# Opening of layer 0: adaptive-modulation columns from single-column matmuls, and a new interleaving of weight splits, norm and first projections

A Trainium2 kernel in Tile, reviewed for correctness before it was run.

## The reference

~~~python
import jax, jax.numpy as jnp
from jax import lax
import numpy as np
D_MODEL = 1024
BATCH = 1
SEQ = 512
DEPTH = 2
RET_HEADS = 4
RET_DK = 128
RET_DV = 256
RET_QK = RET_HEADS * RET_DK
RET_V = RET_HEADS * RET_DV
ROPE_BASE = 10000.0
MAX_POS_OFFSET = 1024
LRU_WIDTH = D_MODEL
LRU_BLOCKS = 16
LRU_BLOCK = LRU_WIDTH // LRU_BLOCKS
LRU_C = 8.0
CONV_W = 4
MLSTM_HEADS = 4
MLSTM_WIDTH = D_MODEL
MLSTM_DH = MLSTM_WIDTH // MLSTM_HEADS
QKV_BLOCK = 4
CHUNK = 64
D_FF = 4 * D_MODEL
N_BRANCH = 3
EPS = 1e-6
IN_SPLITS = (RET_QK, RET_QK, RET_V, RET_V,
             LRU_WIDTH, LRU_WIDTH,
             MLSTM_WIDTH, MLSTM_WIDTH,
             N_BRANCH * D_MODEL)
D_IN = int(sum(IN_SPLITS))
IN_OFFSETS = tuple(int(v) for v in np.cumsum(IN_SPLITS)[:-1])
kernel_name = "hybrid_retention_rglru_mlstm_trunk"
def rms_norm(x, gain):
    xf = x.astype(jnp.float32)
    xf = xf * lax.rsqrt(jnp.mean(xf * xf, axis=-1, keepdims=True) + EPS)
    return xf.astype(x.dtype) * gain
def head_rms_norm(xh):
    xf = xh.astype(jnp.float32)
    xf = xf * lax.rsqrt(jnp.mean(xf * xf, axis=-1, keepdims=True) + EPS)
    return xf.astype(xh.dtype)
def causal_depthwise_conv(x, w, b):
    S = x.shape[1]
    xp = jnp.pad(x, ((0, 0), (CONV_W - 1, 0), (0, 0)))
    y = b
    for k in range(CONV_W):
        y = y + w[k] * xp[:, k:k + S]
    return y
def block_diag_linear(x, w):
    B, S, _ = x.shape
    nb, bs, bo = w.shape
    return jnp.einsum('bsnd,nde->bsne', x.reshape(B, S, nb, bs), w).reshape(B, S, nb * bo)
def rotary(x, positions):
    half = x.shape[-1] // 2
    inv_freq = ROPE_BASE ** (-jnp.arange(half, dtype=jnp.float32) / half)
    ang = positions.astype(jnp.float32)[..., None] * inv_freq
    cos = jnp.cos(ang)[:, :, None, :].astype(x.dtype)
    sin = jnp.sin(ang)[:, :, None, :].astype(x.dtype)
    x1, x2 = x[..., :half], x[..., half:]
    return jnp.concatenate([x1 * cos - x2 * sin, x1 * sin + x2 * cos], axis=-1)
def to_chunks(x):
    B, S, H, d = x.shape
    return x.reshape(B, S // CHUNK, CHUNK, H, d).transpose(1, 0, 3, 2, 4)
def gate_to_chunks(g):
    B, S, H = g.shape
    return g.reshape(B, S // CHUNK, CHUNK, H).transpose(1,0, 3, 2)
def from_chunks(y):
    N, B, H, C, d = y.shape
    return y.transpose(1, 0, 3, 2, 4).reshape(B, N * C, H, d)
def chunked_retention(q, k, v):
    dtype = v.dtype
    q, k, v = q.astype(jnp.float32), k.astype(jnp.float32) * RET_DK ** -0.5, v.astype(jnp.float32)
    B = q.shape[0]
    log_gamma = jnp.log1p(-jnp.exp2(-5.0 - jnp.arange(RET_HEADS, dtype=jnp.float32)))
    pos = jnp.arange(CHUNK, dtype=jnp.float32)
    diff = pos[:, None] - pos[None, :]
    causal = diff >= 0
    decay_intra = jnp.where(causal, jnp.exp(log_gamma[:, None, None] * jnp.where(causal, diff, 0.0)), 0.0)
    decay_q = jnp.exp(log_gamma[:, None] * (pos + 1.0))[:, :, None]
    decay_k = jnp.exp(log_gamma[:, None] * (CHUNK - 1.0 - pos))[:, :, None]
    decay_chunk = jnp.exp(log_gamma * CHUNK)[:, None, None]
    def step(state, qkv):
        qc, kc, vc = qkv
        scores = jnp.einsum('bhid,bhjd->bhij', qc, kc) * decay_intra
        out = (jnp.einsum('bhij,bhje->bhie', scores, vc)
               + jnp.einsum('bhid,bhde->bhie', qc * decay_q, state))
        state = decay_chunk * state + jnp.einsum('bhjd,bhje->bhde', kc * decay_k, vc)
        return state, out
    state0 = jnp.zeros((B, RET_HEADS, RET_DK, RET_DV), jnp.float32)
    _, out = lax.scan(step, state0, (to_chunks(q), to_chunks(k), to_chunks(v)))
    return from_chunks(out).astype(dtype)
def rg_lru(x, w_r, b_r, w_i, b_i, lam):
    dtype = x.dtype
    xf = x.astype(jnp.float32)
    r = jax.nn.sigmoid(block_diag_linear(xf, w_r.astype(jnp.float32)) + b_r)
    i = jax.nn.sigmoid(block_diag_linear(xf, w_i.astype(jnp.float32)) + b_i)
    log_a = -LRU_C * r * jax.nn.softplus(-lam.astype(jnp.float32))
    a = jnp.exp(log_a)
    u = jnp.sqrt(-jnp.expm1(2.0 * log_a)) * (i * xf)
    def combine(left, right):
        a1, b1 = left
        a2, b2 = right
        return a1 * a2, a2 * b1 + b2
    _, h = lax.associative_scan(combine, (a, u), axis=1)
    return h.astype(dtype)
def chunked_mlstm(q, k, v, i_pre, f_pre):
    dtype = v.dtype
    q, k, v = q.astype(jnp.float32), k.astype(jnp.float32) * MLSTM_DH ** -0.5, v.astype(jnp.float32)
    i_pre = i_pre.astype(jnp.float32)
    log_f = jax.nn.log_sigmoid(f_pre.astype(jnp.float32))
    B = q.shape[0]
    causal = jnp.tril(jnp.ones((CHUNK, CHUNK), dtype=bool))
    def step(carry, inp):
        C_s, n_s, m_s = carry
        qc, kc, vc, ic, lfc = inp
        b = jnp.cumsum(lfc, axis=-1)
        D = jnp.where(causal, b[..., :, None] - b[..., None, :] + ic[..., None, :], -jnp.inf)
        inter = b + m_s[..., None]
        m_t = jnp.maximum(inter, jnp.max(D, axis=-1))
        w_inter = jnp.exp(inter - m_t)
        s = jnp.einsum('bhid,bhjd->bhij', qc, kc) * jnp.exp(D - m_t[..., None])
        num = (jnp.einsum('bhij,bhje->bhie', s, vc)
               + w_inter[..., None] * jnp.einsum('bhid,bhde->bhie', qc, C_s))
        den = jnp.sum(s, axis=-1) + w_inter * jnp.einsum('bhid,bhd->bhi', qc, n_s)
        h = num / jnp.maximum(jnp.abs(den), jnp.exp(-m_t))[..., None]
        b_last = b[..., -1]
        m_new = m_t[..., -1]
        w_k = jnp.exp(b_last[..., None] - b + ic - m_new[..., None])
        decay = jnp.exp(b_last + m_s - m_new)
        C_new = decay[..., None, None] * C_s + jnp.einsum('bhjd,bhje->bhde', kc * w_k[..., None], vc)
        n_new = decay[..., None] * n_s + jnp.einsum('bhjd,bhj->bhd', kc, w_k)
        return (C_new, n_new, m_new), h
    carry0 = (jnp.zeros((B, MLSTM_HEADS, MLSTM_DH, MLSTM_DH), jnp.float32),
              jnp.zeros((B, MLSTM_HEADS, MLSTM_DH), jnp.float32),
              jnp.zeros((B, MLSTM_HEADS), jnp.float32))
    _, h = lax.scan(step, carry0, (to_chunks(q), to_chunks(k), to_chunks(v),
                                   gate_to_chunks(i_pre), gate_to_chunks(log_f)))
    return from_chunks(h).astype(dtype)
def hybrid_mixer(h, positions, w_in, lru_conv_w, lru_conv_b, lru_w_r, lru_b_r, lru_w_i, lru_b_i,
                 lru_lambda, m_conv_w, m_conv_b, m_w_q, m_w_k, m_w_v, m_w_if, m_b_if, m_norm,
                 w_br_ret, w_br_lru, w_br_mlstm, w_out):
    B, S, _ = h.shape
    proj = h @ w_in
    rq, rk, rv, rg, lx, ly, mx, mo, gate_pre = jnp.split(proj, IN_OFFSETS, axis=-1)
    q = rotary(rq.reshape(B, S, RET_HEADS, RET_DK), positions)
    k = rotary(rk.reshape(B, S, RET_HEADS, RET_DK), positions)
    v = rv.reshape(B, S, RET_HEADS, RET_DV)
    ret = head_rms_norm(chunked_retention(q, k, v)).reshape(B, S, RET_V) * jax.nn.silu(rg)
    xl = causal_depthwise_conv(lx, lru_conv_w, lru_conv_b)
    lru = rg_lru(xl, lru_w_r, lru_b_r, lru_w_i, lru_b_i, lru_lambda) * jax.nn.gelu(ly)
    xc = jax.nn.silu(causal_depthwise_conv(mx, m_conv_w, m_conv_b))
    mq = block_diag_linear(xc, m_w_q)
    mk = block_diag_linear(xc, m_w_k)
    mv = block_diag_linear(mx, m_w_v)
    if_pre = jnp.concatenate([mq, mk, mv], axis=-1) @ m_w_if + m_b_if
    i_pre, f_pre = jnp.split(if_pre, 2, axis=-1)
    hm = chunked_mlstm(mq.reshape(B, S, MLSTM_HEADS, MLSTM_DH), mk.reshape(B, S, MLSTM_HEADS, MLSTM_DH),
                       mv.reshape(B, S, MLSTM_HEADS, MLSTM_DH), i_pre, f_pre)
    hm = jax.nn.sigmoid(mo) * hm.reshape(B, S, MLSTM_WIDTH)
    mls = head_rms_norm(hm.reshape(B, S, MLSTM_HEADS, MLSTM_DH)).reshape(B, S, MLSTM_WIDTH) * m_norm
    g_ret, g_lru, g_mls = jnp.split(jax.nn.sigmoid(gate_pre), N_BRANCH, axis=-1)
    merged = g_ret * (ret @ w_br_ret) + g_lru * (lru @ w_br_lru) + g_mls * (mls @ w_br_mlstm)
    return merged @ w_out
def squared_relu_mlp(h, w1, w2):
    return jnp.square(jax.nn.relu(h @ w1)) @ w2
def setup_inputs(seed: int = 0) -> dict:
    key = jax.random.key(seed)
    ks = iter(jax.random.split(key, 40))
    def nrm(shape, scale):
        return scale * jax.random.normal(next(ks), shape, jnp.float32)
    L, D, H = DEPTH, D_MODEL, MLSTM_HEADS
    x = nrm((BATCH, SEQ, D), 1.0)
    c = nrm((BATCH, D), 1.0)
    offset = jax.random.randint(next(ks), (BATCH, 1), 0, MAX_POS_OFFSET, dtype=jnp.int32)
    positions = offset + jnp.arange(SEQ, dtype=jnp.int32)[None, :]
    w_ada = nrm((L, D, 6 * D), 0.5 * D ** -0.5)
    b_ada = nrm((L, 6 * D), 0.02)
    norm_mix = 1.0 + nrm((L, D), 0.02)
    norm_mlp = 1.0 + nrm((L, D), 0.02)
    w_in = nrm((L, D, D_IN), D ** -0.5)
    lru_conv_w = nrm((L, CONV_W, LRU_WIDTH), CONV_W ** -0.5)
    lru_conv_b = nrm((L, LRU_WIDTH), 0.02)
    lru_w_r = nrm((L, LRU_BLOCKS, LRU_BLOCK, LRU_BLOCK), LRU_BLOCK ** -0.5)
    lru_b_r = nrm((L, LRU_WIDTH), 0.1)
    lru_w_i = nrm((L, LRU_BLOCKS, LRU_BLOCK, LRU_BLOCK), LRU_BLOCK ** -0.5)
    lru_b_i = nrm((L, LRU_WIDTH), 0.1)
    a_pow_c = jax.random.uniform(next(ks), (L, LRU_WIDTH), jnp.float32, 0.9, 0.999)
    a_base = a_pow_c ** (1.0 / LRU_C)
    lru_lambda = jnp.log(a_base) - jnp.log1p(-a_base)
    m_conv_w = nrm((L, CONV_W, MLSTM_WIDTH), CONV_W ** -0.5)
    m_conv_b = nrm((L, MLSTM_WIDTH), 0.02)
    nqb = MLSTM_WIDTH // QKV_BLOCK
    m_w_q = nrm((L, nqb, QKV_BLOCK, QKV_BLOCK), QKV_BLOCK ** -0.5)
    m_w_k = nrm((L, nqb, QKV_BLOCK, QKV_BLOCK), QKV_BLOCK ** -0.5)
    m_w_v = nrm((L, nqb, QKV_BLOCK, QKV_BLOCK), QKV_BLOCK ** -0.5)
    m_w_if = nrm((L, 3 * MLSTM_WIDTH, 2 * H), (3 * MLSTM_WIDTH) ** -0.5)
    m_b_if = jnp.concatenate([nrm((L, H), 0.1),
                              jnp.linspace(3.0, 6.0, H, dtype=jnp.float32)[None, :] + nrm((L, H), 0.1)], axis=-1)
    m_norm = 1.0 + nrm((L, MLSTM_WIDTH), 0.02)
    w_br_ret = nrm((L, RET_V, D), RET_V ** -0.5)
    w_br_lru = nrm((L, LRU_WIDTH, D), LRU_WIDTH ** -0.5)
    w_br_mlstm = nrm((L, MLSTM_WIDTH, D), MLSTM_WIDTH ** -0.5)
    w_out = nrm((L, D, D), D ** -0.5)
    w_ff1 = nrm((L, D, D_FF), D ** -0.5)
    w_ff2 = nrm((L, D_FF, D), D_FF ** -0.5)
    final_norm = 1.0 + nrm((D,), 0.02)
    return {"x": x, "c": c, "positions": positions, "w_ada": w_ada, "b_ada": b_ada,
            "norm_mix": norm_mix, "norm_mlp": norm_mlp, "w_in": w_in,
            "lru_conv_w": lru_conv_w, "lru_conv_b": lru_conv_b, "lru_w_r": lru_w_r, "lru_b_r": lru_b_r,
            "lru_w_i": lru_w_i, "lru_b_i": lru_b_i, "lru_lambda": lru_lambda,
            "m_conv_w": m_conv_w, "m_conv_b": m_conv_b, "m_w_q": m_w_q, "m_w_k": m_w_k, "m_w_v": m_w_v,
            "m_w_if": m_w_if, "m_b_if": m_b_if, "m_norm": m_norm,
            "w_br_ret": w_br_ret, "w_br_lru": w_br_lru, "w_br_mlstm": w_br_mlstm, "w_out": w_out,
            "w_ff1": w_ff1, "w_ff2": w_ff2, "final_norm": final_norm}
def reference(x, c, positions, w_ada, b_ada, norm_mix, norm_mlp, w_in,
              lru_conv_w, lru_conv_b, lru_w_r, lru_b_r, lru_w_i, lru_b_i, lru_lambda,
              m_conv_w, m_conv_b, m_w_q, m_w_k, m_w_v, m_w_if, m_b_if, m_norm,
              w_br_ret, w_br_lru, w_br_mlstm, w_out, w_ff1, w_ff2, final_norm):
    cond = jax.nn.silu(c)
    for l in range(DEPTH):
        mod = (cond @ w_ada[l] + b_ada[l])[:, None, :]
        sh1, sc1, g1, sh2, sc2, g2 = jnp.split(mod, 6, axis=-1)
        h = rms_norm(x, norm_mix[l]) * (1.0 + sc1) + sh1
        x = x + g1 * hybrid_mixer(h, positions, w_in[l], lru_conv_w[l], lru_conv_b[l], lru_w_r[l], lru_b_r[l],
                                  lru_w_i[l], lru_b_i[l], lru_lambda[l], m_conv_w[l], m_conv_b[l],
                                  m_w_q[l], m_w_k[l], m_w_v[l], m_w_if[l], m_b_if[l], m_norm[l],
                                  w_br_ret[l], w_br_lru[l], w_br_mlstm[l], w_out[l])
        h = rms_norm(x, norm_mlp[l]) * (1.0 + sc2) + sh2
        x = x + g2 * squared_relu_mlp(h, w_ff1[l], w_ff2[l])
    return rms_norm(x, final_norm)
_drawn_inputs = setup_inputs
def setup_inputs(seed=0):
    import zlib
    import numpy as np
    out = dict(_drawn_inputs(seed))
    spreads = {}
    factors = {'norm_mix': 4.342,
     'norm_mlp': 4.416,
     'lru_conv_b': 3.419,
     'lru_b_r': 8.0,
     'lru_b_i': 5.053,
     'm_conv_b': 6.931,
     'm_norm': 25.952,
     'final_norm': 7.721}
    for name, (base, spread) in spreads.items():
        noise = np.random.default_rng([zlib.crc32(name.encode()), seed]).standard_normal(out[name].shape)
        drawn = base * np.exp(spread * noise) if base else spread * noise
        out[name] = __import__('jax').numpy.asarray(drawn.astype(out[name].dtype))
    for name, factor in factors.items():
        out[name] = (out[name] * factor).astype(out[name].dtype)
    return out
~~~

## The kernel before

This version passed the check below.

Parts that the change does not touch are left out, as marked.

~~~python
import math
from contextlib import ExitStack
import numpy as np
import concourse.bass as bass
import concourse.tile as tile
from concourse import mybir
F32 = mybir.dt.float32
F32R = mybir.dt.float32r
I32 = mybir.dt.int32
AF = mybir.ActivationFunctionType
ALU = mybir.AluOpType
P = 128
ALL, HALVES = slice(0, 512), (slice(0, 256), slice(256, 512))
D = 1024
S = 512
KT = D // P
H = 4
EPS = 1e-6
RET_DK = 128
FF_GROUPS = 4
C_NMIX, C_NMLP, C_BADA = 0, 8, 16
C_LCW, C_LCB, C_LBR, C_LBI, C_LAM = 64, 96, 104, 112, 120
C_MCW, C_MCB, C_MNORM = 128, 160, 168
N_PAR = 176
K_ID, K_SELG, K_FREQ, K_SIGN = 0, 128, 192, 193
N_CONST = 194
ADA_ORDER = (
# ... lines 28 to 32 left out
BLOCKS = ((0, 512, 0), (128, 384, 512), (256, 256, 896), (256, 256, 1152))
SW = 1408
M_ORDER = ("mmmmmoommmoo", "mmmommommmoo")
T_RQ, T_RK, T_RV, T_RG, T_LX, T_LY, T_MX, T_MO, T_GATE = 0, 4, 8, 16, 24, 32, 40, 48, 56
class Trunk:
    def __init__(self, ctx, tc, t, out):
        self.tc, self.nc, self.t, self.out = tc, tc.nc, t, out
        self.depth = t["w_in"].shape[0]
        self.sb = ctx.enter_context(tc.tile_pool(name="sb", bufs=1))
        self.pp = ctx.enter_context(tc.tile_pool(name="ps", bufs=1, space=bass.MemoryType.PSUM))
        self.n = 0
    def tile(self, shape, dt, tag, bufs):
        self.n += 1
        return self.sb.tile(shape, dt, tag=tag, bufs=bufs, name=f"{tag}_{self.n}")
    def tmp(self, w=S, p=P, dt=F32):
        return self.tile([P, S], dt, "t", 6)[:p, :w]
    def big(self, dt):
        return self.tile([P, S], dt, "big", 16)
    def psum(self):
        self.n += 1
        return self.pp.tile([P, S], F32, tag="acc", bufs=8, name=f"acc_{self.n}")
# ... lines 54 to 64 left out
    def split(self, hi, lo, src, eng=None):
        self.act(hi, src, AF.Copy)
        self.tt(lo, src, hi.bitcast(F32), ALU.subtract, eng)
    def plan_units(self):
        t, units = self.t, []
        for l in range(self.depth):
            w = t["w_in"][l]
# ... lines 72 to 83 left out
            for s in seq:
                if isinstance(s, int):
                    units.append(w[s])
                else:
                    gates = [w[T_GATE + s[1] * KT + n] for n in range(KT)]
                    units.append(gates[0])
                    for n in range(KT):
                        units += gates[n + 1 : n + 2] + [t["w_br"][l, s[1], n]]
            units += [w[T_GATE + KT + n] for n in range(KT)]
            units += [t["w_br"][l, 1, n] for n in range(KT)]
            units += [t["w_out"][l, n] for n in range(KT)]
            for g in range(FF_GROUPS):
                units += [t["w_ff1"][l, g * KT + n] for n in range(KT)]
                units += [t["w_ff2"][l, g, n] for n in range(KT)]
        self.units = units
        self.split_engine = None
        self.n_dma = self.n_split = self.n_used = 0
        self.raw, self.parts = {}, {}
    def load_raw(self, src, w=KT * P):
        raw = self.tile([P, KT * P], F32, "raw", 3)
        self.nc.sync.dma_start(raw[:, :w], src)
        return raw
    def w_ahead(self, dma, parts):
        end = len(self.units)
        while self.n_dma < min(self.n_used + dma, end):
            self.raw[self.n_dma] = self.load_raw(self.units[self.n_dma])
            self.n_dma += 1
        while self.n_split < min(self.n_used + parts, end):
            self.split_next(self.tile([P, KT * P], F32R, "wh", 3), self.tile([P, KT * P], F32R, "wl", 3))
    def split_next(self, wh, wl):
        self.split(wh, wl, self.raw.pop(self.n_split), self.split_engine)
        self.parts[self.n_split] = (wh, wl)
        self.n_split += 1
    def next_w(self, count=1):
        self.n_used += count
        self.w_ahead(3, 2)
        return self.take_w(count)
    def take_w(self, count):
        return [self.parts.pop(self.n_used - count + i) for i in range(count)]
    def later(self, units, f):
        self.due.append([units, f])
    def step(self, count=1):
        for _ in range(count):
            now = [d for d in self.due if d[0] <= 1]
            self.due = [d for d in self.due if d[0] > 1]
# ... lines 129 to 133 left out
            if self.fill_every and self.fill_at >= self.fill_every and self.filler:
                self.fill_at = 0
                self.filler.pop(0)()
    def mm3(self, ps, wh, wl, xh, xl, first, last):
        mm = self.nc.tensor.matmul
        mm(ps, lhsT=wh, rhs=xh, start=first, stop=False)
        mm(ps, lhsT=wh, rhs=xl, start=False, stop=False)
        mm(ps, lhsT=wl, rhs=xh, start=False, stop=last)
    def project(self, hs):
        (w,) = self.next_w()
# ... lines 144 to 148 left out
        return ps
    def unit_products(self, ps, w, hs, ks, cols):
        for k in ks:
            wh, wl = (a[:, k * P : (k + 1) * P] for a in w)
            self.mm3(ps[:, cols], wh, wl, hs[k][0][:, cols], hs[k][1][:, cols], k == 0, k == KT - 1)
    def update_x(self, hs, gate, follow):
# ... lines 155 to 158 left out
        for n in range(5):
            update(n, self.project(hs), ALL)
        ws = self.next_w(3)
        pss = [self.psum() for _ in range(3)]
        late = None
        for h, cols in enumerate(HALVES):
            for i in range(3):
                self.unit_products(pss[i], ws[i], hs, range(KT), cols)
                update(5 + i, pss[i], cols)
                if late:
                    late()
# ... lines 170 to 172 left out
    def first_units(self, hs_half, late):
        ws = self.next_w(3)
        pss = [self.psum() for _ in range(3)]
        lag = (0, 0, 2)
        hs = None
        for h, cols in enumerate(HALVES):
            hs = hs_half(h)
            for k in range(KT + max(lag)):
                for i in range(3):
                    if 0 <= k - lag[i] < KT:
                        self.unit_products(pss[i], ws[i], hs, (k - lag[i],), cols)
                if k == 1 and late:
                    late()
                    late = None
        self.step(3)
        return hs, pss
    def total(self, ps, src, first=True, last=True):
        mm = self.nc.tensor.matmul
        mm(ps, lhsT=self.ones_r, rhs=src[0], start=first, stop=False)
        mm(ps, lhsT=self.ones_r, rhs=src[1], start=False, stop=last)
    def setup(self):
        nc, t = self.nc, self.t
        one = lambda shape, dt, tag: self.tile(shape, dt, tag, 1)
# ... lines 196 to 198 left out
        nc.sync.dma_start(self.kc, t["consts"])
        self.par = []
        for l in range(self.depth):
            p = one([P, N_PAR], F32, f"par{l}")
            nc.sync.dma_start(p, t["par"][l])
            self.par.append(p)
        self.x = [one([P, S], F32, f"x{k}") for k in range(KT)]
        for k in range(KT):
# ... lines 207 to 209 left out
        self.ident = self.kc[:, K_ID : K_ID + P]
        self.ones = one([P, P], F32, "ones")
        nc.gpsimd.memset(self.ones, 1.0)
        self.ones_r = one([P, P], F32R, "ones_r")
        nc.vector.tensor_copy(self.ones_r, self.ones)
        self.selb = one([P, H * P], F32R, "selb")
        selb = self.tile([P, S], F32, "mg", KT)
        nc.sync.dma_start(selb, t["selb"])
        nc.vector.tensor_copy(self.selb, selb)
        self.eps = one([P, 1], F32, "eps")
        nc.gpsimd.memset(self.eps, EPS)
        self.eps4 = one([P, 1], F32, "eps4")
        nc.gpsimd.memset(self.eps4, 4 * EPS)
        c = self.gcols[:, 8:16]
        self.cond = one([P, KT], F32, "cond")
        th = one([P, KT], F32, "cond_t")
        self.act(th, c, AF.Tanh, scale=0.5)
        self.ts(th, th, 1.0, 0.5, ALU.add, ALU.mult)
        self.tt(self.cond, th, c, ALU.mult)
        self.mod = [one([P, 48], F32, f"mod{l}") for l in range(self.depth)]
        self.gsc = [one([P, 2 * KT], F32, f"gsc{l}") for l in range(self.depth)]
        self.ghalf = [one([P, KT], F32, f"gh{l}") for l in range(self.depth)]
        self.cols = one([P, self.depth * 4 * KT], F32, "cols")
    def small_params(self):
        nc = self.nc
        L = self.depth
        W = L * KT
# ... lines 237 to 243 left out
        pw = self.tile([P, W], I32, "spi", 1)
        for l in range(L):
            p = self.par[l]
            self.ts(self.bias_r[l], p[:, C_LBR : C_LBR + KT], 0.5, None, ALU.mult)
            self.ts(self.bias_i[l], p[:, C_LBI : C_LBI + KT], 0.5, None, ALU.mult)
# ... lines 249 to 276 left out
    def rotary_angles(self):
        nc = self.nc
        self.cos = self.tile([P, S], F32, "cos", 1)
        self.sin = self.tile([P, S], F32, "sin", 1)
        ang, k, m = self.sin, self.cos, self.tmp()
        positions = k.bitcast(I32)
        nc.sync.dma_start(positions, self.t["positions"])
        pool = nc.gpsimd
        pool.tensor_copy(ang, positions)
        pool.tensor_scalar(ang, ang, self.kc[:, K_FREQ : K_FREQ + 1], None, op0=ALU.mult)
        magic = 12582912.0
        pool.tensor_scalar(k, ang, 1 / (2 * math.pi), magic, op0=ALU.mult, op1=ALU.add)
        pool.tensor_scalar(k, k, magic, None, op0=ALU.subtract)
        c1 = 6.28125
        c2 = float(np.float32(np.round((2 * math.pi - c1) * 2.0**22) / 2.0**22))
        c3 = float(np.float32(2 * math.pi - c1 - c2))
        for c in (c1, c2, c3):
            pool.tensor_scalar(m, k, c, None, op0=ALU.mult)
            pool.tensor_tensor(ang, ang, m, op=ALU.subtract)
        lim = 3.1415925
        pool.tensor_scalar(ang, ang, lim, -lim, op0=ALU.min, op1=ALU.max)
    def rotary_tables(self):
        pool, ang, k = self.nc.gpsimd, self.sin, self.tmp()
        self.act(k, ang, AF.Sin, scale=0.5)
        self.act(self.sin, ang, AF.Sin)
        self.act(k, k, AF.Square)
        pool.tensor_scalar(self.cos, k, -2.0, 1.0, op0=ALU.mult, op1=ALU.add)
        pool.tensor_scalar(self.sin, self.sin, self.kc[:, K_SIGN : K_SIGN + 1], None, op0=ALU.mult)
    def ada_unit(self, l, c, i):
        if i == 0:
            self.ada_acc = self.tile([P, S], F32, "ada", 1)
        acc = self.ada_acc
        raw = self.load_raw(self.t["w_ada"][l, c, i])
        for k in range(2):
            w, s = raw[:, k * S : (k + 1) * S], self.cond[:, 2 * i + k : 2 * i + k + 1]
            if i + k == 0:
                self.ts(acc, w, s, None, ALU.mult)
            else:
                self.stt(acc, w, s, acc, ALU.mult, ALU.add)
        if i == 3:
            parts = self.tmp(dt=F32R), self.tmp(dt=F32R)
            self.split(*parts, acc)
            self.later(2, lambda: self.ada_close(l, 4 * c, parts))
    def ada_load(self, l, c, tag="qk"):
        out = []
        for k in range(KT):
            raw = self.tile([P, S], F32, tag, 16 if tag == "big" else 8)
            self.nc.sync.dma_start(raw, self.t["w_ada"][l, c, k // 2, :, (k % 2) * S : (k % 2 + 1) * S])
            out.append(raw)
        return out
    def ada_mixed(self, raws, on_pe):
        acc = self.tile([P, S], F32, "mo", 4)
        for k in range(on_pe, KT):
            if k == on_pe:
                self.ts(acc, raws[k], self.cond[:, k : k + 1], None, ALU.mult)
            else:
                self.stt(acc, raws[k], self.cond[:, k : k + 1], acc, ALU.mult, ALU.add)
        ps = self.psum()
        for k in range(on_pe):
            self.nc.tensor.matmul(ps, lhsT=self.cond_rep[k], rhs=raws[k], start=k == 0, stop=False)
        self.nc.tensor.matmul(ps, lhsT=self.ones, rhs=acc, start=False, stop=True)
        return ps
    def ada_close(self, l, i, parts):
        ps = self.psum()
        self.total(ps, parts)
        self.ada_columns(l, i, ps)
    def ada_columns(self, l, i, ps):
        nc = self.nc
        d = self.tmp()
        ident = self.ident.unsqueeze(1).broadcast_to([P, 4, P])
        self.tt(d.rearrange("p (a b) -> p a b", a=4), ps.rearrange("p (a b) -> p a b", a=4), ident, ALU.mult)
        mod = self.mod[l][:, i : i + 4]
        nc.vector.tensor_reduce(mod, d.rearrange("p (a b) -> p a b", a=4), axis=mybir.AxisListType.X, op=ALU.add)
        self.tt(mod, mod, self.par[l][:, C_BADA + i : C_BADA + i + 4], ALU.add)
        which = ADA_ORDER[i][0]
        if which == 2:
            k = ADA_ORDER[i][1]
            self.ts(self.ghalf[l][:, k : k + 4], mod, 0.5, None, ALU.mult)
        elif which != 5:
            k = ADA_ORDER[i][1]
            second = which == 3
            gain = self.par[l][:, (C_NMLP if second else C_NMIX) + k :][:, :2]
            dst = self.gsc[l][:, (KT if second else 0) + k :][:, :2]
            sc = mod.rearrange("p (a b) -> p a b", b=2)[:, :, 1]
            self.stt(dst, sc, 1.0, gain, ALU.add, ALU.mult)
    def shift_col(self, l, second, k):
        i = ADA_ORDER.index((3 if second else 0, k))
        return self.mod[l][:, i : i + 1]
    def gate2_col(self, l, k):
        i = ADA_ORDER.index((5, k))
        return self.mod[l][:, i : i + 1]
    def square_sum(self, k, cols=ALL):
        if cols.start == 0:
            self.sq_tiles[k] = self.tile([P, S], F32, "sq", 1) if k == 0 else self.tmp()
        sq = self.sq_tiles[k][:, cols]
        self.act(sq, self.x[k][:, cols], AF.Square)
        if 0 < k < KT - 1:
            acc = self.sq_tiles[0][:, cols]
            self.tt(acc, acc, sq, ALU.add)
            if k == KT - 2:
                self.act(sq[:, :1], sq[:, :1], AF.Sqrt)
    def row_scale(self, cols=ALL):
        if cols.start == 0:
            self.rstd = self.tile([P, S], F32, "hm", 2)
        ps = self.psum()[:, cols]
        mm = self.nc.tensor.matmul
        mm(ps, lhsT=self.ones, rhs=self.sq_tiles[0][:, cols], start=True, stop=False)
        mm(ps, lhsT=self.ones, rhs=self.sq_tiles[KT - 1][:, cols], start=False, stop=True)
        r = self.rstd[:, cols]
        self.act(r, ps, AF.Sqrt, scale=1.0 / D, bias=self.eps)
        self.nc.vector.reciprocal(r, r)
    def modulate(self, l, second, k, cols=ALL):
        if cols.start == 0:
            self.h_now[k] = self.tile([P, S], F32R, "hh", KT), self.tile([P, S], F32R, "hl", KT)
        hh, hl = (a[:, cols] for a in self.h_now[k])
        g = self.gsc[l][:, (KT if second else 0) + k :][:, :1]
        sh = self.shift_col(l, second, k)
        t = self.tmp()[:, cols]
        self.stt(t, self.x[k][:, cols], g, self.rstd[:, cols], ALU.mult, ALU.mult)
        self.act(hh, t, AF.Identity, bias=sh)
        self.stt(hl, t, sh, hh.bitcast(F32), ALU.add, ALU.subtract)
        return self.h_now[k]
    def modulated(self, l, second, late):
        def half(h):
            return [self.modulate(l, second, k, HALVES[h]) for k in range(KT)]
        return self.first_units(half, late)
    def norm_half(self, h):
        return lambda: self.row_scale(HALVES[h])
    def first_modulated(self):
        count = 3
        self.split_engine = self.nc.gpsimd
        raws = [self.ada_load(0, 0)]
        self.w_ahead(1, 0)
        raws.append(self.ada_load(0, 1, "big"))
        self.w_ahead(2, 1)
        raws.append(self.ada_load(0, 2, "big"))
        self.w_ahead(3, 2)
        raws.append(self.ada_load(0, 3))
        on_pe = (4, 4, 4, 3)
        rep = self.tile([P, S], F32, "mo", 4)
        self.cond_rep = [rep[:, k * P : (k + 1) * P] for k in range(4)]
        for k, r in enumerate(self.cond_rep):
            self.act(r, self.ones, AF.Copy, scale=self.cond[:, k : k + 1])
        self.row_scale()
        self.w_ahead(3, 3)
        self.n_used = count
        ws = self.take_w(count)
        self.w_ahead(2, 0)
        for tags in (("vh", "vl"), ("sh", "sl")):
            n = KT * P if tags[0] == "vh" else SW
            self.split_next(*(self.tile([P, n], F32R, tag, 1)[:, : KT * P] for tag in tags))
        self.n_used += 2
        ws += self.take_w(2)
        pss = [self.psum() for _ in range(5)]
        hs = []
        for c in range(4):
            self.ada_columns(0, 4 * c, self.ada_mixed(raws[c], on_pe[c]))
            for k in (2 * c, 2 * c + 1):
                hs.append(self.modulate(0, False, k))
            if c:
                for k in (2 * c - 2, 2 * c - 1):
                    for i in range(3):
                        self.unit_products(pss[i], ws[i], hs, (k,), ALL)
        self.unit_products(pss[3], ws[3], hs, range(6), ALL)
        for i in range(4):
            self.unit_products(pss[i], ws[i], hs, (6, 7), ALL)
        self.unit_products(pss[4], ws[4], hs, range(KT), ALL)
        self.split_engine = None
        self.w_ahead(3, 2)
        return hs, pss
    def gate_weights(self, l):
        nc = self.nc
        w = self.tmp()
        nc.sync.dma_start(w[:, :224], self.t["w_qkv_c"][l])
        f = self.tile([P, KT * P], F32, "raw", 3)[:, :768]
        nc.sync.dma_start(f, self.t["w_if"][l])
        a = self.tmp(192)
        for c in range(3):
            fv = f[:, c * 256 : (c + 1) * 256].rearrange("p (t g e) -> p t g e", t=KT, g=8)
            wv = w[:, c * 32 : (c + 1) * 32].rearrange("p (t e) -> p t e", t=KT)
            wv = wv.unsqueeze(2).broadcast_to([P, KT, 8, 4])
            self.tt(fv, fv, wv, ALU.mult)
            nc.vector.tensor_reduce(a[:, c * 64 : (c + 1) * 64], f[:, c * 256 : (c + 1) * 256].rearrange("p (o e) -> p o e", e=4), axis=mybir.AxisListType.X, op=ALU.add)
        kv = w[:, 96:224].rearrange("p (t d e) -> p t d e", t=KT, d=4)
        wv = w[:, :32].rearrange("p (t e) -> p t e", t=KT).unsqueeze(2).broadcast_to([P, KT, 4, 4])
        self.tt(kv, kv, wv, ALU.mult)
        self.gq = self.tile([P, 4 * KT], F32, "gq", 1)
        nc.vector.tensor_reduce(self.gq, w[:, 96:224].rearrange("p (o e) -> p o e", e=4), axis=mybir.AxisListType.X, op=ALU.add)
        self.tt(a[:, :64], a[:, :64], a[:, 64:128], ALU.add)
        self.ts(a[:, 64:128], a[:, :64], 0.5, None, ALU.mult)
        g = self.tile([P, 2, KT, 2, 8], F32R, "gs", 1)
        src = a[:, 64:].rearrange("p (c t g) -> p c t g", c=2, t=KT)
        for c in range(2):
            nc.vector.tensor_copy(g[:, c, :, 0], src[:, c])
            self.tt(g[:, c, :, 1], src[:, c], g[:, c, :, 0].bitcast(F32), ALU.subtract)
        self.gw = g
    def conv(self, ps, cw, cb, j):
        y = self.tmp()
        self.act(y, ps, AF.Identity, scale=cw(3), bias=cb)
        for tap in (2, 1, 0):
            d = 3 - tap
            self.stt(y[:, d:], ps[:, : S - d], cw(tap), y[:, d:], ALU.mult, ALU.add)
        return y
    def m_first(self, l, j, ps):
        par = self.par[l]
        y = self.conv(ps, lambda tap: par[:, C_MCW + tap * KT + j :][:, :1], par[:, C_MCB + j :][:, :1], j)
        mx = self.big(F32)
        self.act(mx, ps, AF.Copy)
        xh, xl = (self.tile([P, S], F32R, "mg", KT) for _ in range(2))
        self.split(xh, xl, mx, self.nc.gpsimd)
        return j, y, mx, xh, xl
    def m_second(self, pg, first):
        j, y, mx, xh, xl = first
        th = self.tmp()
        self.act(th, y, AF.Tanh, scale=0.5)
        self.stt(th, th, 1.0, y, ALU.add, ALU.mult)
        ch, cl = (self.big(F32R) if j < 4 else self.tile([P, S], F32R, "qk", 8) for _ in range(2))
        self.split(ch, cl, th)
        self.m_in[j] = (ch, cl), mx
        self.later(2 if j < KT - 2 else 1, lambda: self.m_gates(pg, j, (ch, cl, xh, xl)))
    def m_gates(self, pg, j, parts):
        ch, cl, xh, xl = parts
        mm = self.nc.tensor.matmul
        wc = self.gw[:, 0, j].rearrange("p a b -> p (a b)")
        wx = self.gw[:, 1, j].rearrange("p a b -> p (a b)")
        mm(pg[:16], lhsT=wc, rhs=ch, start=j == 0, stop=False)
        mm(pg[:16], lhsT=wc, rhs=cl, start=False, stop=False)
        mm(pg[:16], lhsT=wx, rhs=xh, start=False, stop=False)
        mm(pg[:16], lhsT=wx, rhs=xl, start=False, stop=j == KT - 1)
    def m_rows(self, l, pg):
        nc = self.nc
        g16 = self.tmp(p=16)
        self.act(g16, pg[:16], AF.Copy)
        ps = self.psum()
        nc.tensor.matmul(ps[:64], lhsT=self.kc[:16, K_SELG : K_SELG + 64], rhs=g16, start=True, stop=True)
        g = self.tmp(p=64)
        self.act(g, ps[:64], AF.Identity, bias=self.bif[:, l : l + 1])
# ... lines 514 to 517 left out
        self.act(e, f, AF.Abs)
        self.act(e, e, AF.Exp, scale=-1.0)
        self.act(e, e, AF.Ln, bias=self.ones[:H, :1])
        self.stt(f, f, 0.0, e, ALU.min, ALU.subtract)
        z = self.tmp(p=64)
        nc.gpsimd.memset(z, 0.0)
        F = self.tmp(p=H)
        nc.vector.tensor_tensor_scan(F, f, z[:H], 0.0, op0=ALU.add, op1=ALU.add)
# ... lines 526 to 529 left out
        rows = self.tile([P, S], F32R, "sq", 1)
        mr, er = rows[:64], rows[64:]
        nc.vector.tensor_copy(mr, z)
        nc.vector.tensor_copy(er, z)
        self.act(mr[:H], m, AF.Copy)
        self.tt(mr[32 : 32 + H], m, mr[:H].bitcast(F32), ALU.subtract)
        self.tt(F, F, m, ALU.add)
        self.ts(F, F, -2.0, 86.0, ALU.mult, ALU.min)
        self.act(F, F, AF.Exp)
        self.act(er[:H], F, AF.Copy, scale=4 * EPS)
        self.stt(er[32 : 32 + H], F, 4 * EPS, er[:H].bitcast(F32), ALU.mult, ALU.subtract)
        self.rows, self.a_row = rows, a
    def m_columns(self):
        nc, a = self.nc, self.a_row
        pt = self.psum()
        for b in range(4):
            nc.tensor.transpose(pt[:, b * H : (b + 1) * H], a[:, b * P : (b + 1) * P], self.ident[:H, :H])
        self.acol = self.tile([P, 16], F32, "acol", 1)
        nc.vector.tensor_copy(self.acol, pt[:, :16])
    def spread(self, i, h):
        ps = self.psum()
        rows = slice(64 * i, 64 * (i + 1))
        self.nc.tensor.matmul(ps, lhsT=self.selb[rows, h * P : (h + 1) * P], rhs=self.rows[rows], start=True, stop=True)
        return ps
    def scores(self, k, q):
        out = []
        for b, (i0, n, _) in enumerate(BLOCKS):
            if b < 3:
                ps = self.psum()
                out.append((ps, n if b < 2 else 512))
            dst = ps[:, :n] if b < 3 else ps[:, 256:512]
            for c, ((kh, kl), (qh, ql)) in enumerate(zip(k, q)):
                js = slice(b * P, (b + 1) * P)
                self.mm3(dst, kh[:, js], kl[:, js], qh[:, i0:], ql[:, i0:], c == 0, c == len(k) - 1)
        return out
    def weighted(self, raw, weights):
        sh = self.tile([P, SW], F32R, "sh", 1)
        sl = self.tile([P, SW], F32R, "sl", 1)
        at, ss = 0, []
        for (ps, n), w in zip(raw, weights):
            s = self.tmp(n)
            self.tt(s, ps[:, :n], w, ALU.mult)
            self.split(sh[:, at : at + n], sl[:, at : at + n], s)
            at += n
            ss.append(s)
        a, b, c = ss
        eng = self.nc.gpsimd
        self.tt(a[:, P:], a[:, P:], b, ALU.add, eng)
        self.tt(a[:, 256:], a[:, 256:], c[:, :256], ALU.add, eng)
        self.tt(a[:, 256:], a[:, 256:], c[:, 256:], ALU.add, eng)
        total = [self.tile([P, S], F32R, "mg", KT) for _ in range(2)]
        self.split(*total, a)
        return (sh, sl), total
    def attend(self, v, s):
        (vh, vl), (sh, sl) = v, s
        out = []
        for e in range(2):
            ps = self.psum()
            for b, (i0, n, at) in enumerate(BLOCKS):
                ws = slice(b * 256 + e * P, b * 256 + (e + 1) * P)
                self.mm3(ps[:, i0:], vh[:, ws], vl[:, ws], sh[:, at : at + n], sl[:, at : at + n], b == 0, b == 3)
            out.append(ps)
        return out
    def m_blocks(self, l, h):
        if h == 0:
            self.bd = [self.tile([P, n], dt, tag, 1) for n, dt, tag in ((768, F32, "bd"), (S, F32R, "bdh"), (S, F32R, "bdl"))]
# ... lines 596 to 608 left out
    def m_qkv(self, l, h, blocks):
# ... lines 610 to 612 left out
        for c in range(2):
            ws = slice(c * P, (c + 1) * P)
            x = self.m_in[2 * h + c][0]
            ps = self.psum()
            self.mm3(ps, wh[:, ws], wl[:, ws], *x, True, True)
            hi, lo = (self.tile([P, S], F32R, "xs", 4) for _ in range(2))
            scale = 0.25 / 16.0
            self.act(hi, ps, AF.Copy, scale=scale)
            self.stt(lo, ps, scale, hi.bitcast(F32), ALU.mult, ALU.subtract)
            q.append((hi, lo))
            k.append(x)
        vh = self.tile([P, 1024], F32R, "vh", 1)
        vl = self.tile([P, 1024], F32R, "vl", 1)
        for half in range(2):
            ps = self.psum()
            for b in range(2):
                tok = slice((2 * half + b) * P, (2 * half + b + 1) * P)
                for c in range(2):
                    nc.tensor.matmul(ps[:, b * 256 + c * P :][:, :P], lhsT=self.m_in[2 * h + c][1][:, tok], rhs=raw[:, c * P : (c + 1) * P], start=True, stop=True)
            cs = slice(half * S, (half + 1) * S)
            self.split(vh[:, cs], vl[:, cs], ps)
        return q, k, (vh, vl)
    def m_weights(self, h):
        nc = self.nc
        ps = self.spread(0, h)
        out = []
        for b, (i0, n, _) in enumerate(BLOCKS):
            if b < 3:
                w = self.tile([P, S], F32, "mg", KT)
# ... lines 642 to 645 left out
            self.ts(diag, ps[:, b * P : (b + 1) * P], col, 0.0, ALU.subtract, ALU.max)
            self.act(diag, diag, AF.Exp, scale=-1.0)
            nc.gpsimd.affine_select(diag, diag, pattern=[[1, P]], compare_op=ALU.is_ge, fill=0.0, base=0, channel_multiplier=-1)
            if b < 3:
                self.act(w[:, P:n], ps[:, (b + 1) * P :], AF.Exp, scale=-1.0, bias=col)
            else:
                nc.gpsimd.memset(w[:, 256:384], 0.0)
        return out
    def m_finish(self, l, h, s, total, v, gates, out):
        num = self.attend(v, s)
        hm = []
        for e in range(2):
            t = self.tile([P, S], F32, "hm", 2)
            self.stt(t, gates[e], 1.0, num[e], ALU.add, ALU.mult)
            hm.append(t)
        sq = self.squares(hm)
        def close():
            den = self.psum()
            self.total(den, total)
            e2 = self.spread(1, h)
            d2 = self.tmp()
            self.act(d2, den, AF.Square, scale=math.sqrt(4 * EPS))
            self.tt(d2, d2, e2, ALU.max)
            r = self.head_scale(sq, d2)
            for e in range(2):
                self.tt(hm[e], hm[e], r, ALU.mult)
                hi, lo = self.big(F32R), self.big(F32R)
                g = self.par[l][:, C_MNORM + 2 * h + e :][:, :1]
                self.act(hi, hm[e], AF.Copy, scale=g)
                self.stt(lo, hm[e], g, hi.bitcast(F32), ALU.mult, ALU.subtract)
                out.append((hi, lo))
        self.later(1, close)
    def squares(self, parts):
        sq = [self.tmp(), self.tmp()]
        sp = self.tmp(dt=F32R), self.tmp(dt=F32R)
        with self.tc.high_priority(400):
            for e in range(2):
                self.act(sq[e], parts[e], AF.Square)
            self.tt(sq[0], sq[0], sq[1], ALU.add)
            self.split(*sp, sq[0])
        return sp
    def head_scale(self, sq, guard):
# ... lines 688 to 690 left out
        if guard is None:
            self.act(r, ps, AF.Sqrt, scale=4.0 / 256, bias=self.eps4)
        else:
            self.stt(r, ps, 1.0 / 256, guard, ALU.mult, ALU.add)
# ... lines 695 to 697 left out
    def m_out_gate(self, hs):
        ps = self.project(hs)
        th = self.tile([P, S], F32, "mo", 4)
        self.act(th, ps, AF.Tanh, scale=0.5)
        return th
    def mlstm(self, l, hs, first):
# ... lines 704 to 706 left out
        pg = self.psum()
        j, th, rows, waiting = 0, [], False, []
        for c in M_ORDER[min(l, 1)]:
            if c == "m":
                if j == 2:
                    blocks = [self.m_blocks(l, h) for h in range(2)]
                ps = first.pop(0) if first else self.project(hs)
                waiting.append(self.m_first(l, j, ps))
                j += 1
                while len(waiting) > (1 if j < KT else 0):
                    self.m_second(pg, waiting.pop(0))
            else:
                th.append(self.m_out_gate(hs))
                if j == KT and not rows:
                    self.m_rows(l, pg)
                    rows = True
        qkv = self.m_qkv(l, 0, blocks.pop(0))
        out, ret = [], []
        for h in range(H):
# ... lines 726 to 735 left out
            if h == H - 1:
                ret.append(self.rotate(self.project(hs)))
            elif h:
                th.append(self.m_out_gate(hs))
            if h < H - 1:
                qkv = self.m_qkv(l, h + 1, blocks.pop(0))
            else:
                self.ret_values(hs, 0)
            self.m_finish(l, h, s, total, v, th[2 * h :], out)
            if h < 2:
                th.append(self.m_out_gate(hs))
            elif h == 2:
                ret.append(self.rotate(self.project(hs)))
        v = self.ret_values(hs, 1)
        return out, ([ret[0]], [ret[1]], v)
    def rotate(self, ps):
        sw, t1 = self.tmp(), self.tmp()
        self.act(sw[:64], ps[64:], AF.Copy)
        self.act(sw[64:], ps[:64], AF.Copy)
        self.tt(t1, ps, self.cos, ALU.mult)
        self.tt(sw, sw, self.sin, ALU.mult, self.nc.gpsimd)
        self.tt(t1, t1, sw, ALU.add)
        hi, lo = self.tile([P, S], F32R, "qk", 8), self.tile([P, S], F32R, "qk", 8)
        self.split(hi, lo, t1)
        return hi, lo
    def ret_values(self, hs, half):
        if half == 0:
            self.rv = self.next_w(2), (self.tile([P, 1024], F32R, "vh", 1), self.tile([P, 1024], F32R, "vl", 1))
        ws, (vh, vl) = self.rv
        ps = self.psum()
        mm = self.nc.tensor.matmul
        for b in range(2):
            tok = slice((2 * half + b) * P, (2 * half + b + 1) * P)
            for kt in range(KT):
                wh, wl = (a[:, (kt % 4) * 256 : (kt % 4 + 1) * 256] for a in ws[kt // 4])
                hh, hl = hs[kt]
                dst = ps[:, b * 256 : (b + 1) * 256]
                mm(dst, lhsT=hh[:, tok], rhs=wh, start=kt == 0, stop=False)
                mm(dst, lhsT=hh[:, tok], rhs=wl, start=False, stop=False)
                mm(dst, lhsT=hl[:, tok], rhs=wh, start=False, stop=kt == KT - 1)
# ... lines 776 to 779 left out
    def ret_head(self, hs, h, qkv, out):
        q, k, v = qkv
        decay = self.tile([P, 768], F32, "bd", 1)[:, :640]
        self.nc.sync.dma_start(decay, self.t["decay"][h])
        raw = self.scores(k, q)
        sh = self.tile([P, SW], F32R, "sh", 1)
        sl = self.tile([P, SW], F32R, "sl", 1)
# ... lines 787 to 798 left out
        for e in range(2):
            t = self.tile([P, S], F32, "hm", 2)
# ... lines 801 to 812 left out
    def silu2(self, ps):
        th = self.tile([P, S], F32, "mo", 4)
# ... lines 815 to 817 left out
    def lru_proj(self, l, j, hs, out):
        par = self.par[l]
        if j % 2 == 0:
            raw = self.tile([P, 768], F32, "bd", 1)
            self.nc.sync.dma_start(raw[:, :S], self.t["w_ri"][l, j // 2])
            wh = self.tile([P, S], F32R, "bdh", 1)
            wl = self.tile([P, S], F32R, "bdl", 1)
            self.split(wh, wl, raw[:, :S])
            tags = (("vh", KT * P), ("vl", KT * P)) if j % 4 else (("sh", SW), ("sl", SW))
            w2, y2 = (self.tile([P, n], F32, tag, 1)[:, : 2 * S] for tag, n in tags)
# ... lines 828 to 832 left out
        parts = self.tile([P, S], F32R, "xs", 4), self.tile([P, S], F32R, "xs", 4)
# ... lines 834 to 841 left out
    def lru_gates(self, l, j, x, parts, wri, w):
# ... lines 843 to 856 left out
        a, ix = (self.tile([P, S], F32, "qk", 8) for _ in range(2))
# ... lines 858 to 874 left out
    def gate_th(self, hs, tag="mo", bufs=4):
        ps = self.project(hs)
        th = self.tile([P, S], F32, tag, bufs)
# ... lines 878 to 887 left out
    def merge_one(self, n, th, ps, first):
        if first:
            m = self.tile([P, S], F32, "mg", KT)
# ... lines 891 to 896 left out
    def mixer(self, l):
# ... lines 898 to 919 left out
        for n in range(KT):
# ... lines 921 to 924 left out
            hi = self.tile([P, S], F32R, "mg", KT)
            lo = self.tile([P, S], F32R, "qk", 8)
# ... lines 927 to 971 left out
    def finish_half(self, h):
        cols = HALVES[h]
        def late():
            self.row_scale(cols)
            for k in range(KT):
                y = self.tile([P, S], F32, "qk", 8)[:, cols]
# ... lines 978 to 1001 left out
def lay_out(v):
    v = {k: np.asarray(a) for k, a in v.items()}
    L = v["w_in"].shape[0]
    def cols(a):
        return a.reshape(-1, P).T
    def unit(w):
        n = w.shape[-1]
        return w.reshape(KT, P, n // P, P).transpose(2, 1, 0, 3).reshape(n // P, P, KT * P)
# ... lines 1010 to 1061 left out
def kernel(**inputs):
# ... lines 1063 to 1066 left out
    for name, a in lay_out(inputs).items():
        arrays[f"in_{name}"] = a
        t[name] = nc.dram_tensor(f"in_{name}", a.shape, mybir.dt.from_np(a.dtype), kind="ExternalInput").ap()
    out = nc.dram_tensor("out_y", (P, KT, S), F32, kind="ExternalOutput").ap()
# ... lines 1071 to 1076 left out
~~~

## The change

The first four modulation chunks of layer 0 are now produced directly as columns. Each 128-wide slice of the `w_ada` tile becomes the stationary operand and the conditioning column the one-column moving operand, so the replicated `cond_rep` tiles and the identity-mask reduction disappear from this path. The sums of squares are issued early on TensorE, and their square root follows the first VectorE partial sum. The splits of the first five weight units move between the four chunks, so that each projection product is issued soon after its operands exist.

~~~diff
--- before.py
+++ after.py
@@ -323,20 +323,24 @@
             raw = self.tile([P, S], F32, tag, 16 if tag == "big" else 8)
             self.nc.sync.dma_start(raw, self.t["w_ada"][l, c, k // 2, :, (k % 2) * S : (k % 2 + 1) * S])
             out.append(raw)
         return out
-    def ada_mixed(self, raws, on_pe):
+    def ada_sums(self, raws, on_pe):
         acc = self.tile([P, S], F32, "mo", 4)
         for k in range(on_pe, KT):
             if k == on_pe:
                 self.ts(acc, raws[k], self.cond[:, k : k + 1], None, ALU.mult)
             else:
                 self.stt(acc, raws[k], self.cond[:, k : k + 1], acc, ALU.mult, ALU.add)
+        return acc
+    def ada_direct(self, l, i, raws, on_pe, acc):
         ps = self.psum()
-        for k in range(on_pe):
-            self.nc.tensor.matmul(ps, lhsT=self.cond_rep[k], rhs=raws[k], start=k == 0, stop=False)
-        self.nc.tensor.matmul(ps, lhsT=self.ones, rhs=acc, start=False, stop=True)
-        return ps
+        mm = self.nc.tensor.matmul
+        for k in range(on_pe + 1):
+            w, s = (raws[k], self.cond[:, k : k + 1]) if k < on_pe else (acc, self.ones[:, :1])
+            for a in range(4):
+                mm(ps[:, a : a + 1], lhsT=w[:, a * P : (a + 1) * P], rhs=s, start=k + a == 0, stop=False, skip_group_check=True)
+        self.ada_finish(l, i, ps[:, :4])
     def ada_close(self, l, i, parts):
         ps = self.psum()
         self.total(ps, parts)
         self.ada_columns(l, i, ps)
@@ -346,9 +350,12 @@
         ident = self.ident.unsqueeze(1).broadcast_to([P, 4, P])
         self.tt(d.rearrange("p (a b) -> p a b", a=4), ps.rearrange("p (a b) -> p a b", a=4), ident, ALU.mult)
         mod = self.mod[l][:, i : i + 4]
         nc.vector.tensor_reduce(mod, d.rearrange("p (a b) -> p a b", a=4), axis=mybir.AxisListType.X, op=ALU.add)
-        self.tt(mod, mod, self.par[l][:, C_BADA + i : C_BADA + i + 4], ALU.add)
+        self.ada_finish(l, i, mod)
+    def ada_finish(self, l, i, sums):
+        mod = self.mod[l][:, i : i + 4]
+        self.tt(mod, sums, self.par[l][:, C_BADA + i : C_BADA + i + 4], ALU.add)
         which = ADA_ORDER[i][0]
         if which == 2:
             k = ADA_ORDER[i][1]
             self.ts(self.ghalf[l][:, k : k + 4], mod, 0.5, None, ALU.mult)
@@ -374,18 +381,22 @@
             acc = self.sq_tiles[0][:, cols]
             self.tt(acc, acc, sq, ALU.add)
             if k == KT - 2:
                 self.act(sq[:, :1], sq[:, :1], AF.Sqrt)
-    def row_scale(self, cols=ALL):
-        if cols.start == 0:
-            self.rstd = self.tile([P, S], F32, "hm", 2)
+    def row_sums(self, cols=ALL):
         ps = self.psum()[:, cols]
         mm = self.nc.tensor.matmul
         mm(ps, lhsT=self.ones, rhs=self.sq_tiles[0][:, cols], start=True, stop=False)
         mm(ps, lhsT=self.ones, rhs=self.sq_tiles[KT - 1][:, cols], start=False, stop=True)
+        return ps
+    def row_root(self, ps, cols=ALL):
+        if cols.start == 0:
+            self.rstd = self.tile([P, S], F32, "hm", 2)
         r = self.rstd[:, cols]
         self.act(r, ps, AF.Sqrt, scale=1.0 / D, bias=self.eps)
         self.nc.vector.reciprocal(r, r)
+    def row_scale(self, cols=ALL):
+        self.row_root(self.row_sums(cols), cols)
     def modulate(self, l, second, k, cols=ALL):
         if cols.start == 0:
             self.h_now[k] = self.tile([P, S], F32R, "hh", KT), self.tile([P, S], F32R, "hl", KT)
         hh, hl = (a[:, cols] for a in self.h_now[k])
@@ -402,47 +413,56 @@
         return self.first_units(half, late)
     def norm_half(self, h):
         return lambda: self.row_scale(HALVES[h])
     def first_modulated(self):
-        count = 3
-        self.split_engine = self.nc.gpsimd
         raws = [self.ada_load(0, 0)]
         self.w_ahead(1, 0)
         raws.append(self.ada_load(0, 1, "big"))
-        self.w_ahead(2, 1)
+        self.w_ahead(2, 0)
         raws.append(self.ada_load(0, 2, "big"))
-        self.w_ahead(3, 2)
+        self.w_ahead(3, 0)
         raws.append(self.ada_load(0, 3))
-        on_pe = (4, 4, 4, 3)
-        rep = self.tile([P, S], F32, "mo", 4)
-        self.cond_rep = [rep[:, k * P : (k + 1) * P] for k in range(4)]
-        for k, r in enumerate(self.cond_rep):
-            self.act(r, self.ones, AF.Copy, scale=self.cond[:, k : k + 1])
-        self.row_scale()
-        self.w_ahead(3, 3)
-        self.n_used = count
-        ws = self.take_w(count)
-        self.w_ahead(2, 0)
-        for tags in (("vh", "vl"), ("sh", "sl")):
-            n = KT * P if tags[0] == "vh" else SW
-            self.split_next(*(self.tile([P, n], F32R, tag, 1)[:, : KT * P] for tag in tags))
-        self.n_used += 2
-        ws += self.take_w(2)
+        on_pe = 4
+        sums = self.row_sums()
         pss = [self.psum() for _ in range(5)]
-        hs = []
+        ws, hs = [], []
+        def unit(*tags):
+            if tags:
+                n = KT * P if tags[0] == "vh" else SW
+                self.split_next(*(self.tile([P, n], F32R, tag, 1)[:, : KT * P] for tag in tags))
+            else:
+                self.w_ahead(3, len(ws) + 1)
+            ws.append(self.parts.pop(len(ws)))
+        def products(units, ks):
+            for i in units:
+                self.unit_products(pss[i], ws[i], hs, ks, ALL)
         for c in range(4):
-            self.ada_columns(0, 4 * c, self.ada_mixed(raws[c], on_pe[c]))
+            acc = self.ada_sums(raws[c], on_pe)
+            if c == 0:
+                self.row_root(sums)
+            self.ada_direct(0, 4 * c, raws[c], on_pe, acc)
             for k in (2 * c, 2 * c + 1):
                 hs.append(self.modulate(0, False, k))
-            if c:
-                for k in (2 * c - 2, 2 * c - 1):
-                    for i in range(3):
-                        self.unit_products(pss[i], ws[i], hs, (k,), ALL)
-        self.unit_products(pss[3], ws[3], hs, range(6), ALL)
-        for i in range(4):
-            self.unit_products(pss[i], ws[i], hs, (6, 7), ALL)
-        self.unit_products(pss[4], ws[4], hs, range(KT), ALL)
-        self.split_engine = None
+            if c == 0:
+                unit()
+                unit()
+                products((0,), (0, 1))
+            elif c == 1:
+                products((1,), (0, 1))
+                products((0, 1), (2, 3))
+                unit()
+            elif c == 2:
+                products((2,), range(4))
+                products((0, 1, 2), (4, 5))
+                self.n_used = 3
+                self.w_ahead(2, 0)
+                unit("vh", "vl")
+                unit("sh", "sl")
+            else:
+                products((3,), range(6))
+                products((0, 1, 2, 3), (6, 7))
+                products((4,), range(KT))
+        self.n_used = 5
         self.w_ahead(3, 2)
         return hs, pss
     def gate_weights(self, l):
         nc = self.nc
~~~

## The check

The check is the build for the chip, then a run in the instruction-level simulator with its race detector on. The run must end, and the outputs must be finite and agree with the reference within bounds. The ways it can end:

A. it passes
B. a data race: two accesses to the same memory (SBUF, PSUM or DRAM) that nothing orders, a PSUM bank conflict among them
C. a semaphore race: a wait that different increments can meet, or an increment or clear that is not ordered with a wait and can change what the wait sees
D. deadlock or hang: instructions wait on each other for ever, whether the build finds the cycle, the simulator stops, or the run times out
E. NaN or inf turns up in an output or on the way
F. wrong values: finite, but they differ from the reference by more than the check allows
G. a read of memory that was never written or still holds another tile's data, or an access out of bounds
H. the build refuses the kernel: no space, an operand or instruction that the hardware rules do not allow, or a check of the builder such as low-precision accumulation
I. the chip stops the program with an error

## The review, before the run

**Least trusted: the PSUM group in `ada_direct`.** Four columns share one bank, and only the first of 20 matmuls has `start=k + a == 0`.
- The Trainium skill's PSUM page says such a start clears the written-bits of the whole 2 KiB bank over the written quadrants. It also says a later matmul without the flag overwrites where the bit is clear.
- M is 128, so all four quadrants are cleared. Columns 1 to 3 at k=0 overwrite, and k=1..4 accumulate. No second start hits the bank while the tile lives.
- The a=0 and a=1 matmuls at k=0 need the same `raws[0]` tile and the same `cond` column. Neither becomes ready before the other, and the same bank within one tile is serialised.
- No matmul sets `stop`. `skip_group_check=True` is there for interleaved columns. The visible old code never uses that argument, so builder or simulator objections remain a small risk.
- Only `ps[:, :4]` is read, and all of it was written. That read depends on the last matmul of each column.

**Arithmetic.** Formerly every row of `ps` held the sum, and `ident` selected element a·128+p on partition p. Now `lhsT=w[:, a * P : (a + 1) * P]` with a [128,1] moving operand puts that element on partition p, column a. The k=4 trip multiplies `acc` (raws 4..7, already scaled by `cond`) by `self.ones[:, :1]`. All operands are F32, as before. N=1 is within the one-bank limit.

**`ada_finish`.** It adds the bias from one PSUM input and one SBUF input. Other `self.tt` calls without an engine, such as the one in `weighted`, already read PSUM. `ada_columns` passes `mod` and keeps its old behaviour.

**Weight counters.**
- Three `w_ahead(n, 0)` calls give n_dma=3, n_split=0.
- Three `unit()` calls use `w_ahead(3, len(ws) + 1)` with n_used=0. They split and pop units 0, 1 and 2.
- `n_used = 3; w_ahead(2, 0)` loads units 3 and 4 and splits nothing. The tagged calls split and pop 3 and 4.
- `n_used = 5; w_ahead(3, 2)` loads 5..7 and splits 5 and 6. This is the end state of the old code, so the next `next_w` finds part 5.

**Slots.**
- `raw` has 3: units 0..2 fill it. Units 3 and 4 follow splits already written in the code.
- `wh`/`wl` have 3: units 0..2 hold them until the (6, 7) products, which precede the split of unit 5. Units 3 and 4 sit in `vh`/`vl` and `sh`/`sl`.
- `qk` has 8: `raws[3]` waits for `raws[0]`, whose readers are the c=0 sums and matmuls. None of these needs `raws[3]`.
- `big` has 16: `raws[1]` and `raws[2]` fit exactly.
- `mo` has 4: four `acc` tiles, with no `rep` any more.
- PSUM has 8: first writes run sums, ada0, pss0, ada1, pss1, ada2, pss2, ada3, pss3, pss4. The ninth and tenth can take the banks of sums and ada0, released by `row_root` and the first `ada_finish`. No cycle.

**Products.**
- Unit 0 takes k pairs 0-1, 2-3, 4-5, 6-7. Unit 1 takes the same pairs.
- Unit 2 takes 0..3, 4-5, 6-7. Unit 3 takes 0..5, 6-7. Unit 4 takes 0..7.
- Each covers 0..7 once, starting at k=0 and stopping at k=7. `hs` is long enough at every call, and each unit has its own bank.

**Norm.** `row_root(sums)` precedes the first `modulate`, so `rstd` exists. `row_scale` still allocates `rstd` for the half that starts at 0. `sq_tiles[7]` is released by the early `row_sums`.

**Races.** Tile tracks every new access. There is no manual synchronisation.

**Numerics.** This is still an fp32 sum of 1024 terms, only in another order.

Chances: A 82, B 1, C 1, D 3, E 2, F 4, G 2, H 4, I 1.

Forecast: A

## The result

The version passed the check. It also gave the right result on a Trainium2 chip.

## Why

The version passed the check and gave the right result on a Trainium2 chip, so the places below hold together. No run with one of them altered is shown. The slips named here are reasoned from the code and were not run.

**The four columns in one bank.** `ada_direct` issues 5 × 4 = 20 matmuls, and only the first carries `start=k + a == 0`. The Trainium skill's PSUM page says that a starting matmul clears the written-bits of its whole 2 KiB bank over the quadrants it writes, and that a matmul without the flag overwrites where the bit is clear. With 128 output partitions all four quadrants are cleared.

At k=0, column 0 starts and columns 1 to 3 overwrite. Trips k=1 to 4 then add to all four columns. All twenty write one PSUM tile, so their accesses are tracked together, and `self.ada_finish(l, i, ps[:, :4])` reads only columns that were written.

The small slip is `start=k == 0`. Each of the four k=0 matmuls would then clear the bits of the columns before it. At k=1, columns 0 to 2 would overwrite their first partial sum and only column 3 would add. Three columns in four would lose 128 of their 1024 terms, with finite wrong values and no error from the hardware.

No matmul sets `stop`. The same page says the closing flag has no observable effect on trn2.

**The layout.** The old path put the same sums on every partition and picked element a·128+p on partition p with `ident`. The new one uses `lhsT=w[:, a * P : (a + 1) * P]` with a one-column moving operand, which places that element on partition p, column a. For the last trip, `acc` is already scaled by `cond`, so its moving operand is `self.ones[:, :1]`. Using a `cond` column there would scale those terms twice.

**The unit counters.** The three untagged `unit()` calls run with `n_used` at 0 and take units 0 to 2. Then `self.n_used = 3` and `self.w_ahead(2, 0)` load units 3 and 4 without splitting them. If that assignment were missing, `w_ahead(2, 0)` would load nothing, since `n_dma` is already 3. `self.raw.pop(self.n_split)` would then find no entry 3 while the kernel is built. The final `self.n_used = 5` and `self.w_ahead(3, 2)` leave the state that `next_w` expects.

**Weight slots.** `wh` and `wl` have three slots each. Units 0 to 2 keep them until `products((0, 1, 2, 3), (6, 7))`. Units 3 and 4 are split earlier in the code, but into `vh`/`vl` and `sh`/`sl`. Unit 5 asks for a `wh` slot only after those products. A `wh`/`wl` pair for unit 3 would have made its split wait for unit 0's last product, which stands after unit 3's own first products. Whether the scheduler could have worked round that was not run.

**PSUM slots.** Ten tiles share eight banks, which are given out in first-write order. The tiles are the row sums, four modulation tiles and five projections. `pss[3]` and `pss[4]` are ninth and tenth. By then `row_root(sums)` and the first `ada_finish` stand earlier in the code, and neither needs those projections.

**Accumulation.** Every unit starts at k=0, ends at k=7 and covers each k once, in its own bank. `hs` has grown far enough before every `products` call.

The evidence does not settle whether the new order is faster. It also does not show what `skip_group_check=True` suppresses, or whether the build would refuse the kernel without it.

## On a chip

The chip run gave the right result, so the question of values that a simulator pass leaves open is closed for that run by the result shown. Run time on the chip is not shown, so nothing here says whether the new interleaving gains anything.

## The review in hindsight

The review was right, and the deciding step was the trace of the written-bits: "Columns 1 to 3 at k=0 overwrite, and k=1..4 accumulate." That settled the one place where four accumulations share a bank. The counter trace, with `n_dma`, `n_split` and `n_used` given as numbers, and the first-write order of the ten PSUM tiles dealt with the counter and PSUM-slot risks. The builder risk around `skip_group_check=True` stayed open until the run.

At least one change went unmentioned. The old code set `self.split_engine = self.nc.gpsimd` for these splits, and the new code does not, so the subtraction in `split` for units 0 to 4 now runs with `eng=None`. The operands and the operation stay the same, and other splits already run that way, but a full review would have said so in a line.

## What to carry to other kernels

When several accumulations are interleaved in one PSUM bank, write out the written-bit of each column matmul by matmul. By the skill's PSUM page, on trn2 two groups open at once in one bank and quadrant cannot both start. One way is to start on the first matmul issued there and on no later one. The groups must then use disjoint columns, and disjoint partitions within one quadrant are not enough. When a prefetch schedule is rearranged, carry its counters through every call as numbers and compare the end state with what the next consumer expects. List tiles by first write rather than by allocation when counting slots.
